# A change to a kernel

A Trainium2 kernel in raw Bass. Each change is traced through the code before it is run; then its result is given, and at the end why.

## The inputs

From the reference program:

~~~python
D_MODEL = 2048
BATCH = 1
SEQ = 256
DEPTH = 2
CHUNK = 64
N_A = DEPTH // 2
N_B = DEPTH - N_A
CONV_WIDTH = 31
SB_HEADS = 16
SB_HEAD_DIM = D_MODEL // SB_HEADS
Q_BLOCK = 128
PEER_HEADS = 8
N_KEYS = 128
N_EXPERTS = N_KEYS * N_KEYS
PEER_TOPK = 16
D_QUERY = 256
D_QHALF = D_QUERY // 2
TOKEN_BLOCK = 128
ALPHA = (2.0 * DEPTH) ** 0.25
DEEPNORM_BETA = (8.0 * DEPTH) ** -0.25
LN_EPS = 1e-5
kernel_name = "yoco_conformer_stickbreaking_peer"
_drawn_inputs = setup_inputs
def setup_inputs(seed: int = 0) -> dict:
    key = jax.random.key(seed)
    ks = jax.random.split(key, 20)
    D = D_MODEL
    f32 = jnp.float32
    nrm = lambda k, shape, scale: jax.random.normal(k, shape, f32) * scale
    return {
        "x": jax.random.normal(ks[0], (BATCH, SEQ, D), f32),
        "conv_w_in": nrm(ks[1], (N_A, D, 2 * D), D ** -0.5),
        "conv_b_in": nrm(ks[2], (N_A, 2 * D), 0.02),
        "conv_w_dw": nrm(ks[3], (N_A, CONV_WIDTH, 1, D), CONV_WIDTH ** -0.5),
        "conv_b_dw": nrm(ks[4], (N_A, D), 0.02),
        "conv_ln_g": 1.0 + nrm(ks[5], (N_A, D), 0.02),
        "conv_ln_b": nrm(ks[6], (N_A, D), 0.02),
        "conv_w_out": nrm(ks[7], (N_A, D, D), D ** -0.5 * DEEPNORM_BETA),
        "conv_b_out": nrm(ks[8], (N_A, D), 0.02),
        "attn_w_kv": jnp.concatenate([
            nrm(ks[9], (D, D), D ** -0.5),
            nrm(ks[10], (D, D), D ** -0.5 * DEEPNORM_BETA)], axis=1),
        "attn_w_q": nrm(ks[11], (N_B, D, D), D ** -0.5),
        "attn_w_o": nrm(ks[12], (N_B, D, D), D ** -0.5 * DEEPNORM_BETA),
        "peer_w_q": nrm(ks[13], (DEPTH, D, PEER_HEADS * D_QUERY), D ** -0.5),
        "peer_sub_keys": nrm(ks[14], (DEPTH, PEER_HEADS, 2, N_KEYS, D_QHALF), D_QHALF ** -0.5),
        "peer_u": nrm(ks[15], (DEPTH, N_EXPERTS, D), D ** -0.5),
        "peer_v": nrm(ks[16], (DEPTH, N_EXPERTS, D), DEEPNORM_BETA),
        "ln_g": 1.0 + nrm(ks[17], (DEPTH, 2, D), 0.02),
        "ln_b": nrm(ks[18], (DEPTH, 2, D), 0.02),
    }
def setup_inputs(seed=0):
    import zlib
    import numpy as np
    out = dict(_drawn_inputs(seed))
    spreads = {}
    factors = {}
    for name, (base, spread) in spreads.items():
        noise = np.random.default_rng([zlib.crc32(name.encode()), seed]).standard_normal(out[name].shape)
        drawn = base * np.exp(spread * noise) if base else spread * noise
        out[name] = __import__('jax').numpy.asarray(drawn.astype(out[name].dtype))
    for name, factor in factors.items():
        out[name] = (out[name] * factor).astype(out[name].dtype)
    return out
~~~

## The kernel

This version passes the check below. Parts that the changes do not touch are left out, as marked.

~~~python
from contextlib import ExitStack
import concourse.bass as bass
from concourse import mybir
F32 = mybir.dt.float32
F32R = mybir.dt.float32r
U32 = mybir.dt.uint32
ALU = mybir.AluOpType
ACT = mybir.ActivationFunctionType
AX_X = mybir.AxisListType.X
P = 128
LN_EPS = 1e-5
TOPK = 16
RING = 4
U_RING = 8
TURNED = (3, 7)
# ... lines 16 to 22 stand in the diff
PART_LOGITS = 1
PART_INDEX = 15
PART_STEPS = 18
PILOT = 4
# ... lines 27 to 29 left out
def build(nc, x, conv_w_in, conv_b_in, conv_w_dw, conv_b_dw, conv_ln_g, conv_ln_b, conv_w_out, conv_b_out,
          attn_w_kv, attn_w_q, attn_w_o, peer_w_q, peer_sub_keys, peer_u, peer_v, ln_g, ln_b, out):
    _, S, D = x.shape
    KC = D // P
    TB = S // P
# ... lines 35 to 37 left out
    LAYERS, PH, _, NKEY, DQ = peer_sub_keys.shape
    HC = PH * 2
    NEXP = peer_u.shape[1]
    SLOTS = PH * TOPK
    GROUPS = SLOTS // U_RING
    DOTTED = [s for s in range(U_RING) if s not in TURNED]
    NT, ND = len(TURNED), len(DOTTED)
# ... lines 45 to 50 stand in the diff
        return HEAD_STEPS * h + (PART_STEPS if h >= EARLY_HEADS else 0)
    def part_at(tb, half):
        n = 2 * tb + half
        return HEAD_STEPS * (PH if n else EARLY_HEADS) + PART_STEPS * n
    Q = D // 512
# ... lines 56 to 66 left out
    with ExitStack() as ctx:
        def sb(name, shape, dt=F32):
            return ctx.enter_context(nc.sbuf_tensor(name, shape, dt))
        def sem(name):
            return ctx.enter_context(nc.semaphore(name))
        ps = ctx.enter_context(nc.psum_tensor("ps", [P, 8, 512], F32))
# ... lines 73 to 75 left out
        x_chan_at = nc.sbuf_base
# ... lines 77 to 86 left out
        iota_f = sb("iota_f", [P, P])
        NB_IN = 2 * KC
# ... lines 89 to 95 left out
        index_v = sb("index_v", [P, TB, SLOTS], U32)
        gate = sb("gate", [P, TB, SLOTS])
        index_now = sb("index_now", [P, 2, U_RING], U32)
        index_add = sb("index_add", [P, 2, TB, G_RING // TB], U32)
        coef = sb("coef", [P, TB, SLOTS])
        logits = sb("logits", [P, PH, TOPK])
        row_j = sb("row_j", [P, 2, SLOTS], U32)
        row_f = sb("row_f", [P, 2, SLOTS])
        gsum = sb("gsum", [P, 2, PH])
        by_slot = sb("by_slot", [P, TB, 3, P])
        row_e = nc.alloc_sbuf_tensor_at("row_e", [P, TB, 2, SLOTS], F32, offset=vec_at)
        x_hi = nc.alloc_sbuf_tensor_at("x_hi", [P, KC, S], F32R, offset=x_chan_at)
        x_lo = nc.alloc_sbuf_tensor_at("x_lo", [P, KC, S], F32R, offset=work_at + 4 * 12288)
        conv_lo = nc.alloc_sbuf_tensor_at("conv_lo", [P, KC, S], F32R, offset=work_at + 4 * 4096)
        o_hi = nc.alloc_sbuf_tensor_at("o_hi", [P, KC, S], F32R, offset=work_at)
        o_lo = nc.alloc_sbuf_tensor_at("o_lo", [P, KC, S], F32R, offset=work_at + 4 * 8192)
        w_hi = nc.alloc_sbuf_tensor_at("w_hi", [P, 2, D], F32R, offset=ring_at + 4 * 2 * 2 * D)
        w_lo = nc.alloc_sbuf_tensor_at("w_lo", [P, 2, D], F32R, offset=ring_at + 4 * 3 * 2 * D)
        mix = [nc.alloc_sbuf_tensor_at("mix0", [P, NKEY, P], F32, offset=work_at),
# ... lines 115 to 120 stand in the diff
        all_v = nc.alloc_sbuf_tensor_at("all_v", [P, D_RING, HALF], F32, offset=ln_rows_at)
        def view(at, *shape):
            n = 1
            for d in shape:
                n *= d
            v = work[:, at:at + n]
# ... lines 127 to 174 left out
        g_row = [sem(f"g_row{i}") for i in range(G_RING)]
# ... lines 176 to 203 left out
        dot_x_turned, dot_x_taken = sem("dot_x_turned"), sem("dot_x_taken")
        u_turned, u_taken = sem("u_turned"), sem("u_taken")
        h_steps, h_taken = sem("h_steps"), sem("h_taken")
        g_used, d_used = sem("g_used"), sem("d_used")
# ... lines 208 to 213 stand in the diff
        v_taken = sem("v_taken")
        z_ready, rest_ready, o_ready = sem("z_ready"), sem("rest_ready"), sem("o_ready")
        z_abs, z_soft, z_logit, att_masked = sem("z_abs"), sem("z_soft"), sem("z_logit"), sem("att_masked")
        z_copied, z_log, att_exp, o_copied = sem("z_copied"), sem("z_log"), sem("att_exp"), sem("o_copied")
        u_tab = peer_u.rearrange("l e d -> (l e) d")
        v_tab = peer_v.rearrange("l e (c d) -> (l e c) d", c=2)
# ... lines 220 to 241 left out
        def add_tile(k):
            if k < 4:
                return work[:, 16384 + k * HALF:16384 + (k + 1) * HALF]
            return more_add[:, k - 4, :]
# ... lines 246 to 249 left out
        def mix_bank(tb, b):
            return 2 * tb + b
# ... lines 252 to 262 left out
        def _(sp):
# ... lines 264 to 278 left out
            for i, w in enumerate((conv_b_dw, conv_ln_g, conv_ln_b)):
                at = NB_IN + i * KC
                sp.dma_start(vec_raw[at:at + KC, :], w.rearrange("l (r p) -> (l r) p", p=P)).then_inc(vec_loaded, 16)
            taps_by_row = conv_w_dw.rearrange("l w o (c p) -> (l w o c) p", p=P)
            RT = W * KC // 4
# ... lines 284 to 351 left out
        def _(pool):
# ... lines 353 to 357 left out
            pool.affine_select(ident[:, :], ones[:, :], pattern=[[-1, P]], base=0, channel_multiplier=1,
                               compare_op=ALU.is_equal, fill=0.0).then_inc(consts, 1)
# ... lines 360 to 363 left out
            pool.tensor_copy(iota_f[:, :], iota_i).then_inc(consts, 1)
            pool.wait_ge(consts, 8)
            pool.tensor_scalar(alpha_ident[:, :], ident[:, :], ALPHA, None, ALU.mult).then_inc(consts, 1)
            STEPS = 2 * W - 1
            pool.sem_inc(pool_free, 1)
# ... lines 369 to 371 left out
            def convolve(first, last):
                with pool.Fori(first, last) as i:
                    pool.wait_ge(glu_done, i * 4 + 5)
                    pool.sem_inc(pool_tick, 1)
                    pool.wait_ge(pool_fed, i * 2 + 2)
                    pool.sem_inc(pool_tick, 1)
                    pool.wait_ge(pool_steps, i * STEPS + STEPS)
                    pool.sem_inc(pool_tick, 1)
                    pool.tensor_scalar(pool_sum, pool_pad[:, 0:S], pool_tap[:, 0:1], pool_tap[:, W:W + 1],
                                       ALU.mult, ALU.add).then_inc(pool_steps, 1)
# ... lines 382 to 388 left out
                    pool.sem_inc(pool_tick, 1)
# ... lines 390 to 404 left out
            for layer in range(LAYERS):
# ... lines 406 to 408 left out
                for tb in range(TB):
                    if tb == 0:
                        pool.wait_ge(w_split, U_WQ[layer] + HALVES)
                    for part in range(2):
# ... lines 413 to 419 stand in the diff
                                    pool.tensor_copy(index_now[:, half, :],
                                                     index[:, tb, bass.ds(i * (2 * U_RING) + (part * (SLOTS // 2) + half * U_RING), U_RING)]) \
                                        .then_inc(index_copied, 1)
                                    pool.wait_ge(index_copied, i * 2 + (copied + half + 1))
                                    pool.sem_inc(pool_tick, 1)
                                    for s in range(U_RING):
                                        if opening and half == 0 and s == RING:
                                            pool.wait_ge(proj, 2 * (P_WQ[layer] + PANELS))
                                        if s in TURNED:
                                            pool.wait_ge(u_turned, i * (4 * NT) + ((base + half) * (2 * NT) + 2 * TURNED.index(s) + 2))
                                        else:
                                            pool.wait_ge(u_used, i * (2 * ND) + ((base + half) * ND + DOTTED.index(s) + 1))
                                        pool.sem_inc(pool_tick, 1)
                                        pool.indirect_dma_start(
                                            u_tile(s), None, u_tab,
                                            bass.IndirectOffsetOnAxis(ap=index_now[:, half, s:s + 1], axis=0)).then_inc(u_row[s], 16)
                        if tb == 0 and part == 0:
                            gather(0, 1, True)
                            gather(1, groups // 2, False)
# ... lines 439 to 445 stand in the diff
                    pool.sem_inc(pool_tick, 1)
# ... lines 447 to 458 stand in the diff
                rest = SLOTS // per * per
                gather_adds(0, slice(rest, SLOTS), SLOTS - rest, copied + SLOTS // per + 1, layer * TILES + TB * rest + 1)
        @block.tensor
        def _(pe):
# ... lines 463 to 468 stand in the diff
                        pe.wait_ge(x_loaded, 16 * TB)
                    for j in range(KC // 4):
                        if n:
                            pe.wait_ge(ln_steps[n - 1], LN_STEPS * tb + LN_HEAD + j + 1)
                        for c in range(4):
                            mm = pe.transpose(ps[:, Q * tb + j, c * P:(c + 1) * P],
                                              x_tok[:, tb, (4 * j + c) * P:(4 * j + c + 1) * P], ident[:, :])
                        mm.then_inc(xt_ready, 1)
# ... lines 477 to 479 left out
            def multiply_chan(u, j):
                for k in range(KC):
                    for t, (w, xx) in enumerate(passes(k, u, x_hi, x_lo, slice(0, P), slice(0, S))):
                        mm = pe.matmul(ps[:, j, 0:S], w, xx, start=(k == 0 and t == 0), stop=(k == KC - 1 and t == 2))
                mm.then_inc(proj, 1)
            def split_chan(u0, taken0):
                with pe.Fori(0, HALVES // 8) as i:
# ... lines 487 to 490 left out
            def split_tok(u0, hi, lo, ready, add):
                def multiply(k, tb):
                    for q in range(Q):
                        if k == KC - 1 and q:
                            mm.then_inc(bank_sum, 1)
                        for t, (w, xx) in enumerate(passes(k, u0 + k, hi, lo, None, slice(tb * P, (tb + 1) * P))):
                            mm = pe.matmul(ps[:, Q * tb + q, :], xx, w[:, q * 512:(q + 1) * 512],
# ... lines 498 to 500 left out
                for k in range(KC):
                    pe.wait_ge(w_split, u0 + k + 1)
                    ready(k)
                    mm = multiply(k, 0)
                    if k < KC - 2:
                        multiply(k, 1).then_inc(proj, 1)
                mm.then_inc(first_sum, 1)
# ... lines 508 to 518 left out
            RT = W * KC // 4
            for r in range(4):
                mm = pe.transpose(ps[:, 7, r * RT:(r + 1) * RT], taps_raw[0:RT, r, :], ident[0:RT, 0:RT])
            mm.then_inc(vec_t, 1)
            def hidden(first, last):
                with pe.Fori(first, last) as i:
                    for pair in range(2):
                        for m in range(2):
                            bank = 2 * pair + m
                            pe.wait_ge(glu_done, i * 4 + (bank + 1))
                            for kind in range(2):
# ... lines 530 to 532 left out
                                for k in range(KC):
                                    mm = pe.matmul(ps[:, bank, kind * S:(kind + 1) * S], panel_chan(s)[:, k, m * P:(m + 1) * P],
                                                   x_chan[:, k, :], start=(k == 0), stop=(k == KC - 1))
                                mm.then_inc(proj, 1)
# ... lines 537 to 540 left out
            for k in range(PILOT):
                mm = pe.matmul(ps[:, 7, 0:S], pilot_ones, conv[:, k, :], start=(k == 0), stop=(k == PILOT - 1))
            mm.then_inc(ch_stat, 1)
# ... lines 544 to 553 left out
            for n, k in enumerate(CONV_ORDER):
                wait_shifted(pe, k)
                mm = pe.matmul(ps[:, 7, 0:S], mean_ones, conv[:, k, :], start=(n == 0), stop=(n == KC - 1), skip_group_check=True)
                if n == KC - 1:
                    mm.then_inc(ch_stat, 1)
                pe.wait_ge(squared, n + 1)
                mm = pe.matmul(ps[:, 6, 0:S], mean_ones, squares[:, k, :], start=(n == 0), stop=(n == KC - 1), skip_group_check=True)
            mm.then_inc(ch_stat, 1)
# ... lines 562 to 566 left out
            def peer(layer):
                turn_x(1 + 2 * layer)
                pe.wait_ge(sk_loaded, 16 * (layer + 1))
                for j in range(HC // 4):
                    pe.wait_ge(x_split, 16 * layer + j + 1)
                    for c in range(4):
                        mm = pe.transpose(ps[:, j, c * P:(c + 1) * P], sk_raw[:, 4 * j + c, :], ident[:, :])
                    mm.then_inc(sk_ready, 1)
                pe.wait_ge(x_split, 16 * layer + 8)
                pe.wait_ge(sk_taken, 4 * (layer + 1))
                with pe.Fori(0, PANELS // RING) as i:
                    for s in range(RING):
# ... lines 579 to 583 left out
                        for m in range(2):
                            j = 2 * s + m
                            pe.wait_ge(chunk_taken, i * 8 + (8 + 48 * layer + j + 1))
                            for tb in range(TB):
                                mm = pe.matmul(ps[:, j, S + tb * P:S + (tb + 1) * P], q_now[:, j, tb * P:(tb + 1) * P],
                                               sk_t[:, bass.ds(i * 8 + j, 1), :].rearrange("p a b -> p (a b)"),
                                               start=True, stop=True)
                            mm.then_inc(score_ready, 1)
                pe.wait_ge(score_taken, 8 + HC * (layer + 1))
                def turn_slots(tb):
                    pe.wait_ge(route[layer], part_at(tb, 1) + PART_INDEX)
                    n = layer * TB + tb
                    pe.wait_ge(mix_taken, 2 + BATCHES * n)
                    for c in range(2):
# ... lines 598 to 611 stand in the diff
                            k = h * (KC // 2) + c
                            mm = pe.transpose(turned_banks(h)[:, c, :], x_tok[:, tb, k * P:(k + 1) * P], ident[:, :])
                        mm.then_inc(dot_x_turned, 1)
                    pe.wait_ge(dot_x_taken, 2 * (layer * TB + tb + 1))
                def turned_dots(tb, i):
                    base = (layer * TB + tb) * GROUPS
                    for e, s in enumerate(TURNED):
                        n = base * NT + e
                        pe.wait_ge(u_row[s], i * 16 + (base + 1) * 16)
                        for h in range(2):
                            pe.wait_ge(u_taken, i * (2 * NT) + (2 * n + h + 1))
                            for c in range(KC // 2):
                                k = h * (KC // 2) + c
                                mm = pe.transpose(turned_banks(h)[:, c, :], u_tile(s)[:, k * P:(k + 1) * P], ident[:, :])
                            mm.then_inc(u_turned, 1)
                        pe.wait_ge(h_taken, i * NT + (n + 1))
                        for h in range(2):
                            pe.wait_ge(u_taken, i * (2 * NT) + (2 * n + h + 3))
                            for c in range(KC // 2):
                                mm = pe.matmul(ps[:, 2 + e, 0:P], u_chan[:, h, c, :], x_dot[:, h * (KC // 2) + c, :],
                                               start=(h == 0 and c == 0), stop=(h == 1 and c == KC // 2 - 1), skip_group_check=True)
                            mm.then_inc(h_steps, 1)
                turn_dot_x(0)
                with pe.Fori(0, GROUPS) as i:
                    turned_dots(0, i)
                turn_dot_x(1)
                turned_dots(1, 0)
# ... lines 639 to 655 stand in the diff
                        residual(tb, q)
                def weigh(row, tile):
                    for tb in range(TB):
                        for q in range(Q // 2, Q):
                            mm = pe.matmul(ps[:, dense_bank(tb, q), :], mix[tb][:, row, :], tile[:, q * 512 - HALF:(q + 1) * 512 - HALF],
                                           start=False, stop=True, skip_group_check=True)
                    return mm
# ... lines 663 to 667 left out
                for k in range(D_RING):
                    pe.wait_ge(v_last[k % 2], (2 * layer + k // 2 + 1) * 16)
                    mm = weigh(full * D_RING + k, last_v[:, k % 2, :]).then_inc(d_used, 1)
# ... lines 671 to 722 left out
        def _(act):
# ... lines 724 to 746 left out
            def exp_of(layer, tb, half):
                act.wait_ge(route[layer], part_at(tb, half) + PART_LOGITS)
                part = logits[:, half * (PH // 2):(half + 1) * (PH // 2), :]
# ... lines 750 to 756 left out
            with act.Fori(0, KC // 4) as i:
                for b in range(4):
                    act.wait_ge(proj, i * 8 + (2 * b + 2))
                    act.sem_inc(act_tick, 1)
                    act.wait_ge(glu_done, i * 4 + (b + 3))
                    act.sem_inc(act_tick, 1)
                    act.activation(sig[:, b % 2, :], ps[:, b, S:2 * S], ACT.Sigmoid,
                                   bias=vec[:, bass.ds(i * 4 + (KC + b), 1)]).then_inc(sig_ready, 1)
# ... lines 765 to 777 left out
            def swish(k):
# ... lines 779 to 782 left out
                act.activation(x_hi[:, k, :], conv[:, k, :], ACT.Copy).then_inc(ch_act, 1)
# ... lines 784 to 789 left out
            def peer(layer):
# ... lines 791 to 795 left out
                for j in range(4):
                    act.wait_ge(sk_ready, 4 * layer + j + 1)
                    act.activation(sk_t[:, 4 * j:4 * j + 4, :], ps[:, j, :].rearrange("p (a b) -> p a b", a=4),
                                   ACT.Copy).then_inc(sk_taken, 1)
                for c in range(0, HC, 2):
                    for m in range(c, c + 2):
# ... lines 802 to 804 left out
                        act.activation(q_now[:, m % 8, :], ps[:, m % 8, 0:S], ACT.Copy).then_inc(chunk_taken, 1)
                        if m + 2 < HALVES:
                            round_half(U_WQ[layer] + m + 2)
                    for m in range(c, c + 2):
                        act.wait_ge(score_ready, HC * layer + m + 1)
                        act.activation(score[:, :, m * NKEY:(m + 1) * NKEY],
                                       ps[:, m % 8, S:2 * S].rearrange("p (t k) -> p t k", t=TB), ACT.Copy).then_inc(score_taken, 1)
                    if c == 2 * EARLY_HEADS:
                        exp_of(layer, 0, 0)
                def take_slots(tb):
                    n = layer * TB + tb
                    act.wait_ge(u_used, ND * (1 + (n + 1) * GROUPS))
                    act.wait_ge(h_taken, NT * (1 + (n + 1) * GROUPS))
                    act.activation(coef[:, tb, :], coef[:, tb, :], ACT.Gelu).then_inc(gelu_done, 1)
                    act.wait_ge(slot_ready, n + 1)
# ... lines 820 to 833 stand in the diff
                        act.wait_ge(dot_x_turned, 2 * (layer * TB + tb) + h + 1)
                        act.activation(x_dot[:, h * (KC // 2):(h + 1) * (KC // 2), :], turned_banks(h), ACT.Copy).then_inc(dot_x_taken, 1)
                def take_turned(tb, i):
                    for e in range(NT):
                        n = (layer * TB + tb) * GROUPS * NT + e
                        for h in range(2):
                            act.wait_ge(u_turned, i * (2 * NT) + (2 * NT + 2 * n + h + 1))
                            act.sem_inc(act_tick, 1)
                            act.wait_ge(h_steps, i * (2 * NT) + (2 * n + h + 1))
                            act.sem_inc(act_tick, 1)
                            act.activation(u_chan[:, h, :, :], turned_banks(h), ACT.Copy).then_inc(u_taken, 1)
                take_dot_x(0)
                exp_of(layer, 0, 1)
                with act.Fori(0, GROUPS // 2) as i:
                    take_turned(0, i)
                exp_of(layer, 1, 0)
                with act.Fori(GROUPS // 2, GROUPS) as i:
                    take_turned(0, i)
                exp_of(layer, 1, 1)
                act.wait_ge(route[layer], part_at(1, 1) + PART_STEPS)
                take_dot_x(1)
                take_turned(1, 0)
# ... lines 856 to 866 stand in the diff
                with act.Fori(0, GROUPS - 2) as i:
                    weigh_pair(i)
                    take_turned(1, i + 2)
                with act.Fori(GROUPS - 2, BATCHES // 2) as i:
# ... lines 871 to 883 stand in the diff
            peer(0)
            for u in range(2):
                round_half(U_K + u)
            take_x(2)
            for u in range(U_K + 2, U_Q + 2):
                round_half(u)
                c = u - 2
                if c < U_V:
                    act.wait_ge(proj, IN_HALVES + c + 1)
                    act.activation(k_t[:, c - U_K, :], ps[:, c % 8, 0:S], ACT.Copy).then_inc(chunk_taken, 1)
                elif c == U_Q - 1:
                    act.wait_ge(first_sum, 2)
                    for b in range(8):
                        if b == Q:
                            act.wait_ge(proj, 2 * P_Q)
                        act.activation(v_tok[:, b // Q, (b % Q) * 512:(b % Q + 1) * 512], ps[:, b, :], ACT.Copy).then_inc(v_taken, 1)
            act.preload_act_table_set("natural_log_exp_and_others")
            for t in range(-1, HEADS + 3):
                if t + 3 < HEADS + 2:
                    round_half(U_Q + t + 3)
                if t + 1 < HEADS:
                    h = t + 1
                    act.wait_ge(proj, IN_HALVES + U_Q + h + 1)
                    act.activation(q_t[:, h, :], ps[:, 6 + h % 2, 0:S], ACT.Copy, scale=SCALE).then_inc(chunk_taken, 1)
# ... lines 908 to 911 left out
                if 0 <= t - 3:
                    h = t - 3
                    act.wait_ge(o_ready, h + 1)
                    act.activation(o_hi[:, h, :], ps[:, 4 + h % 2, 0:S], ACT.Copy).then_inc(o_copied, 1)
                if 0 <= t < HEADS:
                    h = t
                    act.wait_ge(z_abs, h + 1)
                    act.activation(soft[:, h % 3, :], soft[:, h % 3, :], ACT.Exp, scale=-1.0).then_inc(z_log, 1)
                    act.wait_ge(z_log, 2 * h + 1)
                    act.activation(soft[:, h % 3, :], soft[:, h % 3, :], ACT.Ln, bias=1.0).then_inc(z_log, 1)
                if t + 1 < HEADS:
# ... lines 923 to 926 left out
                    act.activation(att[:, h % 5, :], ps[:, h % 2, 0:AW], ACT.Copy).then_inc(z_copied, 1)
# ... lines 928 to 931 left out
        def _(dve):
            dve.sem_inc(u_used, ND)
            dve.sem_inc(h_taken, NT)
            dve.sem_inc(g_used, G_RING)
            dve.sem_inc(glu_done, 4)
# ... lines 937 to 939 left out
            STEPS = W + 1
            def convolve(first, last):
                with dve.Fori(first, last) as i:
                    def gated(b, to):
                        dve.wait_ge(sig_ready, i * 4 + (b + 1))
                        dve.scalar_tensor_tensor(out=to, in0=ps[:, b, 0:S], scalar=vec[:, bass.ds(i * 4 + b, 1)],
                                                 in1=sig[:, b % 2, :], op0=ALU.add, op1=ALU.mult).then_inc(glu_done, 1)
# ... lines 947 to 951 left out
                    for b in range(1, 4):
                        e = b % 2
                        at = b * STEPS
# ... lines 955 to 1024 left out
            def norm(n, tb, wait_bank):
                at = LN_STEPS * tb
# ... lines 1027 to 1062 left out
            def route_head(layer, h):
                done = route[layer]
                at = head_at(h)
# ... lines 1066 to 1074 left out
            def route_part(layer, tb, half):
                done = route[layer]
                at = part_at(tb, half)
# ... lines 1078 to 1107 left out
                dve.tensor_scalar(index_v[:, tb, slots], row_f[:, 0, slots], 2.0, float(2 * layer * NEXP), ALU.mult, ALU.add).then_inc(done, 1)
                dve.wait_ge(route_exp, 2 * TB * layer + 2 * tb + half + 1)
                dve.tensor_reduce(gsum[:, 0, heads], logits[:, heads, :], AX_X, ALU.add).then_inc(done, 1)
                dve.wait_ge(done, at + 16)
                dve.reciprocal(gsum[:, 1, heads], gsum[:, 0, heads]).then_inc(done, 1)
                dve.wait_ge(done, at + 17)
                dve.tensor_tensor(out=gate[:, tb, slots].rearrange("p (h k) -> p h k", k=TOPK), in0=logits[:, heads, :],
                                  in1=gsum[:, 1, heads].unsqueeze(2).to_broadcast([P, HH, TOPK]), op=ALU.mult).then_inc(done, 1)
                dve.wait_ge(done, at + 18)
            def x_low(n):
                for b in range(8):
                    tb, j = b // Q, b % Q
                    dve.wait_ge(xt_taken, 8 * n + b + 1)
                    part = (slice(None), slice(4 * j, 4 * j + 4), slice(tb * P, (tb + 1) * P))
                    dve.tensor_tensor(out=x_lo[part], in0=ps[:, b, :].rearrange("p (a b) -> p a b", a=4),
                                      in1=x_hi[part].bitcast(F32), op=ALU.subtract).then_inc(x_split, 1)
            def peer(layer):
# ... lines 1125 to 1131 left out
                def mixer_sum(tb, q):
                    if q == 0:
                        dve.wait_ge(g_used, G_RING + (layer + 1) * TILES - 1 + tb)
# ... lines 1135 to 1139 left out
                def dot(tb, s, landed_at, slot):
                    dve.wait_ge(u_row[s], landed_at)
                    dve.scalar_tensor_tensor(out=u_tile(s), in0=u_tile(s), scalar=1.0, in1=x_tok[:, tb, :],
                                             op0=ALU.mult, op1=ALU.mult, accum_out=coef[:, tb, slot]).then_inc(u_used, 1)
                def take_dot(tb, e, steps, slot):
                    dve.wait_ge(h_steps, steps)
                    block = ps[:, 2 + e, 0:P]
                    dve.scalar_tensor_tensor(out=block, in0=block, scalar=1.0, in1=ident[:, :],
                                             op0=ALU.mult, op1=ALU.mult, accum_out=coef[:, tb, slot]).then_inc(h_taken, 1)
                def dots(tb, first, last):
                    base = (layer * TB + tb) * GROUPS
                    with dve.Fori(first, last) as i:
                        for s in range(U_RING):
                            if s in TURNED:
                                e = TURNED.index(s)
                                take_dot(tb, e, i * (2 * NT) + (2 * ((base - 1) * NT + e) + 4), bass.ds(i * U_RING + s - U_RING, 1))
                            else:
                                dot(tb, s, i * 16 + (base + 1) * 16, bass.ds(i * U_RING + s, 1))
                def last_dot(tb, e):
                    s = TURNED[e]
                    take_dot(tb, e, 2 * (((layer * TB + tb + 1) * GROUPS - 1) * NT + e) + 4, slice(SLOTS - U_RING + s, SLOTS - U_RING + s + 1))
                def opening_dots(tb, first, last):
                    for s in range(first, last):
                        if s not in TURNED:
                            dot(tb, s, ((layer * TB + tb) * GROUPS + 1) * 16, slice(s, s + 1))
                        elif tb:
                            last_dot(tb - 1, TURNED.index(s))
                def weights(tb):
                    dve.wait_ge(gelu_done, layer * TB + tb + 1)
                    dve.tensor_tensor(out=coef[:, tb, :], in0=coef[:, tb, :], in1=gate[:, tb, :], op=ALU.mult).then_inc(coef_done, 1)
                def add(k, tb, n, slot):
                    dve.wait_ge(g_row[k], n[0])
# ... lines 1172 to 1184 stand in the diff
                    if h == PH - 1:
                        opening_dots(0, 0, RING)
                    route_head(layer, h)
                route_part(layer, 0, 1)
                opening_dots(0, RING, U_RING)
                dots(0, 1, GROUPS // 2)
                route_part(layer, 1, 0)
                dots(0, GROUPS // 2, GROUPS)
                route_part(layer, 1, 1)
                opening_dots(1, 0, U_RING)
                weights(0)
# ... lines 1196 to 1202 stand in the diff
                    last_dot(1, e)
                weights(1)
# ... lines 1205 to 1214 stand in the diff
                    for m in range(G_RING):
                        n = FIRST_ADDS + m
                        k = n % G_RING
                        add(k, n % TB, (i * 16 + (layer * uses[k] + n // G_RING + 1) * 16, i * G_RING + (G_RING + layer * TILES + n - 1)),
                            bass.ds(i * (G_RING // TB) + n // TB, 1))
# ... lines 1220 to 1227 left out
            for t in range(-1, HEADS + 3):
# ... lines 1229 to 1235 left out
                if 0 <= t < HEADS:
# ... lines 1237 to 1241 left out
                    dve.scalar_tensor_tensor(out=soft[:, h % 3, :], in0=z, scalar=-1.0, in1=z,
                                             op0=ALU.mult, op1=ALU.max).then_inc(z_abs, 1)
                if 0 <= t - 1 < HEADS:
# ... lines 1245 to 1251 left out
                    dve.tensor_tensor(out=diagonal, in0=diagonal, in1=causal[:, :].unsqueeze(1).to_broadcast([P, 2, P]),
                                      op=ALU.mult).then_inc(z_soft, 1)
                if 0 <= t - 2 < HEADS:
# ... lines 1255 to 1257 left out
                    dve.scalar_tensor_tensor(out=diagonal, in0=diagonal, scalar=1.0,
                                             in1=causal[:, :].unsqueeze(1).to_broadcast([P, 2, P]),
                                             op0=ALU.min, op1=ALU.mult).then_inc(att_masked, 1)
# ... lines 1261 to 1284 left out
~~~

## The check

Each version is built for the chip and then run in the instruction-level simulator with its race detector on. The run must end, and the outputs must be finite and agree with the reference within bounds. A version can fail by a data race, a semaphore race, a deadlock, NaN or inf, wrong values, a read of memory that it has not written, or a refusal by the build. The simulator fills memory that was never written with NaN and refuses most reads of bytes that still belong to an earlier tile.

## Change 1, to the kernel above

~~~diff
--- before.py
+++ after.py
@@ -16,7 +16,10 @@
 G_RING = 6
 D_RING = 4
 BATCH = 4
-FIRST_ADDS = 16
+SETS = 4
+PAIR = 2
+FIRST_ADDS = 10
+OPEN_GATHERS = 24
 LN_STEPS = 13
 LN_HEAD = 9
 HEAD_STEPS = 31
@@ -45,6 +48,7 @@
     HALF = D // 2
     TILES = TB * SLOTS
     BATCHES = P // BATCH
+    ROUNDS = P // (SETS * PAIR)
     ALPHA = (2.0 * LAYERS) ** 0.25
     SCALE = float(P) ** -0.5
     def head_at(h):
@@ -115,6 +119,7 @@
                nc.alloc_sbuf_tensor_at("mix1", [P, NKEY, P], F32, offset=ring_at)]
         hot_1 = nc.alloc_sbuf_tensor_at("hot_1", [P, 2, BATCH, P], F32, offset=x_chan_at)
         hot_2 = nc.alloc_sbuf_tensor_at("hot_2", [P, 2, BATCH, P], F32, offset=x_chan_at + 4 * 1024)
+        hot_set = nc.alloc_sbuf_tensor_at("hot_set", [P, SETS, 2, PAIR, P], F32, offset=x_chan_at)
         more_add = nc.alloc_sbuf_tensor_at("more_add", [P, 2, HALF], F32, offset=x_chan_at + 4 * 2048)
         x_dot = nc.alloc_sbuf_tensor_at("x_dot", [P, KC, P], F32, offset=x_chan_at + 4 * 2048)
         last_v = nc.alloc_sbuf_tensor_at("last_v", [P, 2, HALF], F32, offset=x_chan_at)
@@ -208,6 +213,8 @@
         gelu_done, coef_done = sem("gelu_done"), sem("coef_done")
         slot_ready, slot_taken = sem("slot_ready"), sem("slot_taken")
         hot_made, hot_ready = sem("hot_made"), sem("hot_ready")
+        set_made, set_weighed, set_weighed_pool = sem("set_made"), sem("set_weighed"), sem("set_weighed_pool")
+        set_used = sem("set_used")
         mix_ready, mix_taken = sem("mix_ready"), sem("mix_taken")
         x_scaled, dense_sum = sem("x_scaled"), sem("dense_sum")
         act_tick = sem("act_tick")
@@ -413,7 +420,7 @@
                         pool.wait_ge(route[layer], part_at(tb, part) + PART_INDEX)
                         groups = GROUPS // 2
                         base = (layer * TB + tb) * GROUPS + part * groups
-                        copied = layer * (TB * GROUPS + SLOTS // 3 + 1) + tb * GROUPS + part * groups
+                        copied = layer * (TB * GROUPS + SLOTS // 3 + 1 - OPEN_GATHERS // G_RING) + tb * GROUPS + part * groups
                         def gather(first, last, opening):
                             with pool.Fori(first, last) as i:
                                 for half in range(2):
@@ -439,7 +446,29 @@
                         else:
                             gather(0, groups // 2, False)
                 per = G_RING // TB
-                copied = layer * (TB * GROUPS + SLOTS // per + 1) + TB * GROUPS
+                opened = OPEN_GATHERS // G_RING
+                copied = layer * (TB * GROUPS + SLOTS // per + 1 - opened) + TB * GROUPS - opened
+                def gather_add(n):
+                    pool.wait_ge(g_used, layer * TILES + n + 1)
+                    pool.indirect_dma_start(
+                        add_tile(n % G_RING), None, v_tab,
+                        bass.IndirectOffsetOnAxis(ap=index_v[:, n % TB, n // TB:n // TB + 1], axis=0)).then_inc(g_row[n % G_RING], 16)
+                for n in range(G_RING):
+                    if n == 2:
+                        pool.wait_ge(h_steps, 2 + 2 * NT * GROUPS * TB * (layer + 1))
+                    gather_add(n)
+                pool.wait_ge(slot_taken, layer * TB + 2)
+                for r in range(ROUNDS):
+                    for m in range(SETS // 2, SETS):
+                        n = r * SETS + m
+                        pool.wait_ge(set_made, layer * ROUNDS * SETS + n + 1)
+                        pool.tensor_tensor(out=hot_set[:, m, 0, :, :], in0=hot_set[:, m, 0, :, :],
+                                           in1=by_slot[:, 1, 2, n * PAIR:(n + 1) * PAIR].unsqueeze(2).to_broadcast([P, PAIR, P]),
+                                           op=ALU.mult).then_inc(set_weighed_pool, 1)
+                    if r < FIRST_ADDS:
+                        gather_add(G_RING + r)
+                for n in range(G_RING + FIRST_ADDS, OPEN_GATHERS):
+                    gather_add(n)
                 def gather_adds(half, first_slot, count, copies, n):
                     pool.tensor_copy(index_add[:, half, :, 0:count], index_v[:, :, first_slot]).then_inc(index_copied, 1)
                     pool.wait_ge(index_copied, copies)
@@ -447,12 +476,10 @@
                     for k in range(TB * count):
                         pool.wait_ge(g_used, n + k)
                         pool.sem_inc(pool_tick, 1)
-                        if k == 2:
-                            pool.wait_ge(h_steps, 2 + 2 * NT * GROUPS * TB * (layer + 1))
                         pool.indirect_dma_start(
                             add_tile(k), None, v_tab,
                             bass.IndirectOffsetOnAxis(ap=index_add[:, half, k % TB, k // TB:k // TB + 1], axis=0)).then_inc(g_row[k], 16)
-                with pool.Fori(0, SLOTS // (2 * per)) as i:
+                with pool.Fori(opened // 2, SLOTS // (2 * per)) as i:
                     for half in range(2):
                         gather_adds(half, bass.ds(i * (2 * per) + half * per, per), per, i * 2 + (copied + half + 1),
                                     i * (2 * G_RING) + (layer * TILES + half * G_RING + 1))
@@ -463,6 +490,7 @@
             pe.sem_inc(d_used, D_RING)
             pe.sem_inc(u_turned, 2 * NT)
             pe.sem_inc(h_steps, 2)
+            pe.sem_inc(set_used, SETS)
             def turn_x(n):
                 for tb in range(TB):
                     if n == 0 and tb == 0:
@@ -598,14 +626,23 @@
                         pe.transpose(ps[:, slot_bank(tb), c * P:(c + 1) * P], row_e[:, tb, c, :], ident[:, :])
                     pe.wait_ge(coef_done, n + 1)
                     pe.transpose(ps[:, slot_bank(tb), 2 * P:3 * P], coef[:, tb, :], ident[:, :]).then_inc(slot_ready, 1)
-                def mix_pair(tb, i):
-                    at = (layer * TB + tb) * BATCHES
+                def mix_pair(i):
                     for b in range(2):
-                        pe.wait_ge(hot_ready, i * 2 + (at + b + 1))
-                        pe.wait_ge(mix_taken, i * 2 + (at + b + 1))
+                        pe.wait_ge(hot_ready, i * 2 + (layer * BATCHES + b + 1))
+                        pe.wait_ge(mix_taken, i * 2 + (layer * TB * BATCHES + b + 1))
                         for k in range(BATCH):
-                            mm = pe.matmul(ps[:, mix_bank(tb, b), k * P:(k + 1) * P], hot_2[:, b, k, :], hot_1[:, b, k, :], start=True, stop=True)
+                            mm = pe.matmul(ps[:, mix_bank(0, b), k * P:(k + 1) * P], hot_2[:, b, k, :], hot_1[:, b, k, :], start=True, stop=True)
                         mm.then_inc(mix_ready, 1)
+                def mix_round(i):
+                    for m in range(SETS):
+                        at = layer * ROUNDS * SETS // 2 + m % 2 + 1
+                        pe.wait_ge(set_weighed if m < SETS // 2 else set_weighed_pool, i * (SETS // 2) + at)
+                        if m % 2 == 0:
+                            pe.wait_ge(mix_taken, i * 2 + ((layer * TB + 1) * BATCHES + m // 2 + 1))
+                        for k in range(PAIR):
+                            at = (m % 2 * PAIR + k) * P
+                            mm = pe.matmul(ps[:, mix_bank(1, m // 2), at:at + P], hot_set[:, m, 1, k, :], hot_set[:, m, 0, k, :], start=True, stop=True)
+                        mm.then_inc(set_used, 1)
                 def turn_dot_x(tb):
                     for h in range(2):
                         for c in range(KC // 2):
@@ -639,17 +676,17 @@
                 turn_slots(0)
                 turned_dots(1, 1)
                 with pe.Fori(0, GROUPS - 2) as i:
-                    mix_pair(0, i)
+                    mix_pair(i)
                     turned_dots(1, i + 2)
                 with pe.Fori(GROUPS - 2, BATCHES // 2) as i:
-                    mix_pair(0, i)
+                    mix_pair(i)
                 turn_slots(1)
                 for tb in range(TB):
                     for q in range(Q // 2):
                         mm = residual(tb, q)
                     mm.then_inc(x_scaled, 1)
-                with pe.Fori(0, BATCHES // 2) as i:
-                    mix_pair(1, i)
+                with pe.Fori(0, ROUNDS) as i:
+                    mix_round(i)
                 pe.wait_ge(mix_taken, 2 + BATCHES * TB * (layer + 1))
                 for tb in range(TB):
                     for q in range(Q // 2, Q):
@@ -820,14 +857,16 @@
                     act.activation(by_slot[:, tb, :, :], ps[:, slot_bank(tb), 0:3 * P].rearrange("p (a b) -> p a b", a=3), ACT.Copy) \
                        .then_inc(slot_taken, 1)
                 def take_mix(tb, i, b):
-                    at = (layer * TB + tb) * BATCHES
-                    act.wait_ge(mix_ready, i * 2 + (at + b + 1))
+                    if tb == 0:
+                        act.wait_ge(mix_ready, i * 2 + (layer * BATCHES + b + 1))
+                    else:
+                        act.wait_ge(set_used, i * SETS + (SETS + layer * ROUNDS * SETS + 2 * b + 2))
                     act.activation(mix[tb][:, :, bass.ds(i * (2 * BATCH) + b * BATCH, BATCH)],
                                    ps[:, mix_bank(tb, b), :].rearrange("p (k a) -> p a k", k=BATCH), ACT.Copy).then_inc(mix_taken, 1)
-                def weigh_hot(tb, i, b):
+                def weigh_hot(i, b):
                     for k in range(BATCH):
                         last = act.activation(hot_1[:, b, k, :], hot_1[:, b, k, :], ACT.Copy,
-                                              scale=by_slot[:, tb, 2, bass.ds(i * (2 * BATCH) + (b * BATCH + k), 1)])
+                                              scale=by_slot[:, 0, 2, bass.ds(i * (2 * BATCH) + (b * BATCH + k), 1)])
                     last.then_inc(hot_ready, 1)
                 def take_dot_x(tb):
                     for h in range(2):
@@ -856,11 +895,11 @@
                 take_slots(0)
                 act.wait_ge(slot_taken, layer * TB + 1)
                 take_turned(1, 1)
-                made = layer * TB * 2 * BATCHES
+                made = layer * 2 * BATCHES
                 def weigh_pair(i):
                     for b in range(2):
                         act.wait_ge(hot_made, i * 4 + (made + 2 * b + 2))
-                        weigh_hot(0, i, b)
+                        weigh_hot(i, b)
                         if b:
                             take_mix(0, i, 0)
                     take_mix(0, i, 1)
@@ -871,13 +910,23 @@
                     weigh_pair(i)
                 take_slots(1)
                 act.wait_ge(slot_taken, layer * TB + 2)
-                made = (layer * TB + 1) * 2 * BATCHES
-                with act.Fori(0, BATCHES // 2) as i:
-                    for b in range(2):
-                        act.wait_ge(hot_made, i * 4 + (made + 2 * b + 2))
-                        weigh_hot(1, i, b)
-                        if b:
-                            take_mix(1, i, 0)
+                def weigh_set(i, m):
+                    act.wait_ge(set_made, i * SETS + (layer * ROUNDS * SETS + m + 1))
+                    for k in range(PAIR):
+                        last = act.activation(hot_set[:, m, 0, k, :], hot_set[:, m, 0, k, :], ACT.Copy,
+                                              scale=by_slot[:, 1, 2, bass.ds(i * (SETS * PAIR) + (m * PAIR + k), 1)])
+                    last.then_inc(set_weighed, 1)
+                def weigh_round(i, first):
+                    weigh_set(i, 0)
+                    if not first:
+                        take_mix(1, i - 1, 1)
+                    weigh_set(i, 1)
+                    take_mix(1, i, 0)
+                with act.Fori(0, 1) as i:
+                    weigh_round(i, True)
+                with act.Fori(1, ROUNDS) as i:
+                    weigh_round(i, False)
+                with act.Fori(ROUNDS - 1, ROUNDS) as i:
                     take_mix(1, i, 1)
                 for tb in range(TB):
                     norm(2 * layer + 1, tb)
@@ -1172,13 +1221,22 @@
                     dve.wait_ge(g_used, n[1])
                     dve.scalar_tensor_tensor(out=add_sum(tb), in0=add_tile(k), scalar=coef[:, tb, slot], in1=add_sum(tb),
                                              op0=ALU.mult, op1=ALU.add).then_inc(g_used, 1)
-                def masks(tb, b):
-                    if layer or tb or b:
-                        dve.wait_ge(mix_ready, (layer * TB + tb) * BATCHES + b - 1)
+                def masks(b):
+                    if layer or b:
+                        dve.wait_ge(mix_ready, layer * BATCHES + b - 1)
+                    if layer and b < 2:
+                        dve.wait_ge(set_used, SETS + layer * ROUNDS * SETS)
                     for c, hot_c in enumerate((hot_1, hot_2)):
                         dve.tensor_tensor(out=hot_c[:, b % 2, :, :], in0=iota_f[:, :].unsqueeze(1).to_broadcast([P, BATCH, P]),
-                                          in1=by_slot[:, tb, c, b * BATCH:(b + 1) * BATCH].unsqueeze(2).to_broadcast([P, BATCH, P]),
+                                          in1=by_slot[:, 0, c, b * BATCH:(b + 1) * BATCH].unsqueeze(2).to_broadcast([P, BATCH, P]),
                                           op=ALU.is_equal).then_inc(hot_made, 1)
+                def mask_set(r, m):
+                    n = layer * ROUNDS * SETS + r * SETS + m
+                    t = (r * SETS + m) * PAIR
+                    dve.wait_ge(set_used, n + 1)
+                    by_m = by_slot[:, 1, 0:2, t:t + PAIR].unsqueeze(3).to_broadcast([P, 2, PAIR, P])
+                    dve.tensor_tensor(out=hot_set[:, m, :, :, :], in0=iota_f[:, :].unsqueeze(1).unsqueeze(1).to_broadcast([P, 2, PAIR, P]),
+                                      in1=by_m, op=ALU.is_equal).then_inc(set_made, 1)
                 for h in range(PH):
                     if h == EARLY_HEADS:
                         route_part(layer, 0, 0)
@@ -1196,7 +1254,7 @@
                 dots(1, 1, 2)
                 dve.wait_ge(slot_taken, layer * TB + 1)
                 for b in range(BATCHES):
-                    masks(0, b)
+                    masks(b)
                     if b < 28 and b % 2:
                         dots(1, 2 + b // 2, 3 + b // 2)
                 for e in range(NT):
@@ -1205,10 +1263,11 @@
                 uses = [-(-(TILES - k) // G_RING) for k in range(G_RING)]
                 dve.wait_ge(slot_taken, layer * TB + 2)
                 dve.wait_ge(x_scaled, (layer + 1) * TB)
-                for b in range(BATCHES):
-                    masks(1, b)
-                    if b % 2:
-                        n = b // 2
+                dve.wait_ge(mix_ready, (layer + 1) * BATCHES)
+                for n in range(ROUNDS):
+                    for m in range(SETS):
+                        mask_set(n, m)
+                    if n < FIRST_ADDS:
                         add(n % G_RING, n % TB, ((layer * uses[n % G_RING] + n // G_RING + 1) * 16, G_RING + layer * TILES + n - 1),
                             slice(n // TB, n // TB + 1))
                 with dve.Fori(0, (TILES - FIRST_ADDS) // G_RING) as i:
~~~

### Trace

1. The hunks, in order.
- Constants: SETS=4, PAIR=2, FIRST_ADDS 16→10, OPEN_GATHERS=24; ROUNDS=128/8=16.
- New view `hot_set` at `x_chan_at`; new semaphores `set_made`, `set_weighed`, `set_weighed_pool`, `set_used`.
- Pool: `copied` rebased twice; 24 gathers read `index_v` directly; Pool weighs sets 2 and 3; the gather loop starts at 2.
- PE: `set_used` seeded with 4; `mix_pair` serves block 0 only; `mix_round` serves block 1 in banks `mix_bank(1, b)`=2,3.
- ACT: `take_mix` waits on `set_used` for block 1; `weigh_set` and `weigh_round` are new; `made` rebased.
- DVE: `masks` block 0 only, `mask_set` new, waits added, adds 0..9 in rounds.

2. Space of `hot_set`: 4*2*2*128 = 2048 floats, exactly `hot_1` (1024) plus `hot_2` (1024). It ends at `x_chan_at + 4*2048`, where `more_add` and `x_dot` start, so gathers into tiles 4 and 5 do not touch it. It aliases `hot_1`, `hot_2`, `x_hi` and `last_v`.

3. Can `mask_set` overwrite a live `hot_1`? DVE first executes `dve.wait_ge(mix_ready, (layer + 1) * BATCHES)`. `mix_pair` now gives 32 per layer, so 32 means every block-0 matmul is done, and ACT's weighing precedes those. In layer 1, `masks(0)` and `masks(1)` wait for `set_used` ≥ 4+64 = 68, all of layer 0's sets. Both directions are closed.

4. `mix_ready` in `masks`: layer 0 b=2 waits 1, b=31 waits 30; layer 1 b=0 waits 31, b=2 waits 33. Each covers batch b-2. `hot_made` rises by 64 per layer, matching `made = layer * 2 * BATCHES`; `hot_ready` rises by 32, matching `layer * BATCHES + b + 1`.

5. `set_used` ring. Layer 0, round 0, m=0 waits 1, already seeded. Round 1, m=0 waits 5: set 0's matmuls are done. Round 15, m=3 waits 64, so 60 sets are used, set 59 being the previous occupant. Layer 1, round 0 waits 65 at m=0, and 68 exist. Only PE increments this semaphore, and matmuls complete in program order.

6. PE waits: layer 0, i=0: `set_weighed` 1 and 2, `set_weighed_pool` 1 and 2; i=15: 31 and 32 on each. Layer 1 adds 32. ACT gives two per round, Pool two per round. The shadowed name `at` is rebuilt before each use, first as the wait base and then as the column, so no stale value is used.

7. Bank reuse. `mix_taken` for m=0 waits 2i+33, for m=2 waits 2i+34. With the seed of 2 implied by `2 + BATCHES * TB * (layer + 1)`, i=1 needs 35, that is 33 batches taken: block 1's round 0 half 0. At i=0 the banks last held turned dots (`ps[:, 2 + e, 0:P]`). Does DVE's read end before PE writes? `last_dot` increments `h_taken`, ACT waits for it before Gelu, DVE waits `gelu_done`, and only then come the sets. Ordered.

8. ACT reads bank 2 after `set_used` ≥ 4+4i+2, while PE may write bank 3 only; the next write of bank 2 waits for the take. Reads of bank 3 wait +4. The order of takes is (0,0), (0,1), (1,0), …, (15,0), (15,1), 32 in all. The last half is taken by `act.Fori(ROUNDS - 1, ROUNDS)`.

9. Token arithmetic: DVE uses t=(4r+m)*2, ACT scale 8i+2m+k, Pool slice 2n:2n+2 with n=4r+m, PE columns (m%2*2+k)*128 in bank m//2. Token = 8r+4(m//2)+2(m%2)+k, and `take_mix` writes at 8i+4b. Equal. `hot_set[:, m, 0]` carries the weight, `[m, 1]` is the stationary side, as with `hot_1` and `hot_2`.

10. Operand shapes. `mask_set` has free dims 2,2,128 on output and both inputs; in1's steps are 128,1,0. The Trainium skill describes the tensor_tensor layout as three 3-D patterns in its page on DVE scalar operands, and takes partitions from dim 0 separately. Three free dims fit. Pool's multiply has two free dims, all SBUF fp32, no PSUM. Starts are 4-byte aligned and all operands start at partition 0.

11. Pool inputs: it waits `slot_taken` ≥ 2·layer+2 for `by_slot`, and `set_made` ≥ 64·layer+n+1 for the mask. Is a Pool-to-Pool dependency involved? Only through the reuse of a set: each multiply reads DVE's bytes and works in place. The next mask over that set waits through PE's use, itself behind `set_weighed_pool`.

12. Direct gathers: `index_v` is increment 15 of `route_part` (the reduce is 16 and `at + 16` follows it). Pool has waited `PART_INDEX` for all four parts. Layer 1 overwrites `index_v` after DVE has consumed every gather through `g_row`, so the offset reads are finished.

13. Gather ring: gather n waits 256·layer+n+1. n=0 needs 1 of the seeded 6; n=6 needs 7, that is add 0. Tiles 2..5 stay behind the `h_steps` wait at n==2 by queue issue, protecting `x_dot` under `more_add`. The removed k==2 wait in the loop named the same value, already met.

14. Copies: u gathers make 32; the loop starts at i=2, giving 4+28+0+1=33. i=20, half 1 gives 70, the tail 71. Per layer 32+43-4=71 matches both rebased bases. First loop slot is 12, tile 24; its `g_used` wait is 25. The tail starts at tile 252.

15. Adds: 10 static, then 246/6=41 trips, 256 exactly. m=0: n=10, k=4, second landing 32, `g_used` 15, coefficient column 5. Last trip i=40, m=5: n=255, k=3, column 7+120=127, landing 640+48=688=43·16, and `uses[3]`=43. Consistent.

16. Deadlock question: Pool round r weighs sets 2 and 3, then gathers 6+r after add r. DVE's add r follows its four masks and needs gather r, issued up front or in round r-6. Masks of r+1 need PE's round r, which needs Pool's weighing of r, done before that gather. ACT's take of (r-1,1) needs Pool's weighing of r-1. At r=9 gather 15 needs add 9, which is the last static one; gathers 16..23 need adds 10..17 from the loop, which need gathers 10..17, with 16 freed by add 10. No cycle.

17. ACT waits on `set_made` at 4i+m+1; its in-place activation precedes the matmul. `mix[1]` in the ring is first written after every dot through the chain of step 7, and the PE reads of the u tiles precede `h_steps` and `h_taken`.

18. SP's wait before loading `last_v` over `hot_set` is left out. A wait on `mix_taken` would still cover all sets, since its total stays 64 per layer; a wait on the old `mix_ready` total could never be met. The printed lines do not show which, so no fault rests on it.

19. Weighing: no fault is found in the printed code. The riskiest new access is DVE's `mask_set` over the storage of `hot_1`/`hot_2` and over sets weighed on two engines; `dve.wait_ge(mix_ready, (layer + 1) * BATCHES)` and `dve.wait_ge(set_used, n + 1)` close it. The forecast is a pass, with a hang through an unseen wait on `mix_ready` as the main residual risk.

Verdict before the run: it passes the check (chance of passing: 83 in 100).

### Result

The version passed the check. It also gave the right result on a Trainium2 chip.

## Why change 1 passed

A near version deadlocked:

~~~text
DeadlockException: Deadlock detected!
simulate(): machine quiescent with 17 timeline(s) still parked — deadlock:
  core 0 I-13843: parked on SemWait { wait: SyncWait { sync_type: semaphore, id: 190, ant_name: Some("set_used"), wait_mode: sem_ge_imm, wait_value: Some(51), wait_reg: None }, receive_overhead_ns: 7 }
  core 0 I-15883: parked on SemWait { wait: SyncWait { sync_type: semaphore, id: 180, ant_name: Some("d_used"), wait_mode: sem_ge_reg, wait_value: None, wait_reg: Some("SP_tmp_163") }, receive_overhead_ns: 0 }
[cut]
~~~

From that version to this one:

~~~diff
--- before.py
+++ after.py
@@ -466,6 +466,7 @@
                                            in1=by_slot[:, 1, 2, n * PAIR:(n + 1) * PAIR].unsqueeze(2).to_broadcast([P, PAIR, P]),
                                            op=ALU.mult).then_inc(set_weighed_pool, 1)
-                    gather_add(G_RING + r)
-                for n in range(G_RING + ROUNDS, OPEN_GATHERS):
+                    if r < FIRST_ADDS:
+                        gather_add(G_RING + r)
+                for n in range(G_RING + FIRST_ADDS, OPEN_GATHERS):
                     gather_add(n)
                 def gather_adds(half, first_slot, count, copies, n):
~~~

The riskiest place is Pool's stream, where in rounds 0 to 9 a gather follows the round's weighing of sets 2 and 3 and stands before the next round's. Gather `n` waits for `g_used` ≥ n+1 in layer 0. Six are seeded, so gather 6+r needs add r. DVE issues add r inside round r only under `if n < FIRST_ADDS`, that is for rounds 0 to 9. Pool's matching `if r < FIRST_ADDS` stops its interleaved gathers at 15, which needs `g_used` 16, reached by add 9. Gathers 16 to 23 come after Pool's last weighing, so they hold back no set.

The near version had no such guard. At r=10 Pool issued gather 16, which needs 17, hence add 10. That add stands in DVE's `Fori` after all 16 rounds. Pool therefore never weighed round 11's sets 2 and 3. PE finished sets 0 and 1 of round 11 and left `set_used` at 4+44+2 = 50. DVE passed its waits for 49 and 50 in round 12, then parked at m=2 on 50+1 = 51, exactly the `set_used` value in the message. The `d_used` wait on SP is likely downstream of the same stall.

The deciding rule comes from the code: each engine's in-order stream must not put a wait before work on which the awaited increment depends. The chip result was right; the near version on a chip is not run.

The trace in hindsight. The forecast was right. Step 16 decided it: it followed Pool's gather 6+r to DVE's add r, placed add 9 as the last static one, and put gathers 16 to 23 against adds 10 to 17 of the later loop. That is the edge on which the near version hung. Step 18 rested on left-out SP lines; the pass settles that no unseen wait there hangs. The order of the `last_v` load against the last set matmuls showed no race in the simulator and gave the right result on the chip.

To carry over. When ring-limited gathers are interleaved with other work on one engine's queue, compare the trip count of the gathers with that of the adds that free their slots on the other engine. For the first gather beyond the interleaved adds, check that its wait does not stand before work which the later adds need.
